# A change to a kernel

A Trainium2 kernel in raw Bass. Each change is traced through the code before it is run; then its result is given, and at the end why.

## The inputs

From the reference program:

~~~python
D_MODEL = 1024
BATCH = 1
SEQ = 256
DEPTH = 2
HEAD_DIM = 64
HEADS_PER_GROUP = 8
DILATION_GROUPS = ((128, 1), (512, 4), (2048, 16))
N_GROUPS = len(DILATION_GROUPS)
ATTN_WIDTH = N_GROUPS * HEADS_PER_GROUP * HEAD_DIM
ATTN_OUT_WIDTH = HEADS_PER_GROUP * HEAD_DIM
CONV_CH = D_MODEL
CONV_WIDTH = 31
D_FF = ((8 * D_MODEL // 3 + 255) // 256) * 256
IN_WIDTH = 3 * ATTN_WIDTH + 2 * CONV_CH + 2 * D_MODEL
ROPE_THETA = 10000.0
Q_BLOCK = 128
EPS = 1e-6
NEG = -1e30
RNN_WIDTH = 1024
RNN_BLOCKS = 16
RNN_CONV = 4
LRU_C = 8.0
NSA_HEADS = 16
NSA_KV_HEADS = 4
GQA_REP = NSA_HEADS // NSA_KV_HEADS
CMP_BLOCK = 32
CMP_STRIDE = 16
CMP_HIDDEN = 128
SLC_BLOCK = 64
SLC_TOPK = 4
WINDOW = 256
Q_CHUNK = 64
FORCE_BONUS = 1.0e4
ROPE_THETA_2 = 500000.0
ROPE_DIM = HEAD_DIM // 4
SC_WIDTH = D_MODEL
SC_CONV = 3
D_FF_2 = 2816
FFN_CONV = 3
NEG_2 = -1e30
AB_SPLITS = (RNN_WIDTH, RNN_WIDTH, NSA_HEADS * HEAD_DIM) + (NSA_KV_HEADS * HEAD_DIM,) * 6 + (3 * NSA_HEADS,)
def setup_inputs(seed=0):
    out = dict(first_inputs(seed))
    for name, value in second_inputs(seed + 1).items():
        if name != "x":
            out[name + "_2"] = value
    return out
def setup_inputs(seed=0):
    import zlib
    import numpy as np
    out = dict(_drawn_inputs(seed))
    spreads = {}
    factors = {'ffn1_norm': 2.679,
     'mix_norm': 3.199,
     'q_norm': 8.0,
     'k_norm': 8.0,
     'conv_ln_g': 2.694,
     'ffn2_norm': 3.201,
     'norm_ffn_post_2': 3.105,
     'lru_b_r_2': 8.0,
     'lru_b_i_2': 8.0,
     'cmp_pe_k_2': 45.493,
     'cmp_pe_v_2': 8.0,
     'sc_conv_b_2': 6.031,
     'ffn_conv_b_2': 3.492}
    for name, (base, spread) in spreads.items():
        noise = np.random.default_rng([zlib.crc32(name.encode()), seed]).standard_normal(out[name].shape)
        drawn = base * np.exp(spread * noise) if base else spread * noise
        out[name] = __import__('jax').numpy.asarray(drawn.astype(out[name].dtype))
    for name, factor in factors.items():
        out[name] = (out[name] * factor).astype(out[name].dtype)
    return out
~~~

## The kernel

This version passes the check below. Parts that the changes do not touch are left out, as marked.

~~~python
import math
from contextlib import ExitStack
import numpy as np
import concourse.bass as bass
from concourse import mybir
ALU = mybir.AluOpType
ACT = mybir.ActivationFunctionType
F32 = mybir.dt.float32
F32R = mybir.dt.float32r
X_AXIS = mybir.AxisListType.X
P = 128
D_MODEL = 1024
SEQ = 256
DEPTH = 2
KT = D_MODEL // P
TT = SEQ // P
D_FF = 2816
FT = D_FF // P
HD = 64
# ... lines 20 to 22 left out
QT = GROUPS * GT
# ... lines 24 to 27 left out
NSA_HEADS = 16
NSA_KV = 4
# ... lines 30 to 45 left out
class Count:
    def __init__(self):
        self.count, self.now, self.per, self.before = {}, None, {}, {}
    def next(self, sem, k=1):
        self.count[sem.name] = n = self.count.get(sem.name, 0) + k
        return n if self.now is None else self.now * self.per[sem.name] + n
# ... lines 52 to 57 left out
        self.before = {name: self.count.get(name, 0) for name in self.per}
    def turned(self, number):
# ... lines 60 to 64 left out
def vector_columns():
# ... lines 66 to 74 left out
            n += width
    for name, width in (("c", KT), ("rnn_conv_w", KT * RNN_TAPS), ("rnn_conv_b", KT), ("b_r", KT), ("b_i", KT),
                        ("lam", KT), ("sc_conv_w", KT * SHORT_TAPS), ("sc_conv_b", KT), ("pe_k", CMP_BLOCK // 2),
                        ("pe_v", CMP_BLOCK // 2), ("wk2", P), ("wv2", HD)):
        at[name, 0] = n
        n += width
# ... lines 81 to 88 stand in the diff
                      ("cmp0", N_CMP), ("cmp1", N_CMP), ("seen0", 1), ("seen1", 1),
# ... lines 90 to 96 stand in the diff
    t = {}
    eye = np.eye(P, dtype=np.float64)
    t["identity"] = eye
    t["mean_all"] = np.full((P, P), 1.0 / D_MODEL)
    head = np.kron(np.eye(P // HD), np.ones((HD, HD)))
    t["mean_head"] = head / HD
    def rotation(half):
        r = np.zeros((HD, HD))
        for d in range(half):
            r[d + half, d] = -1.0
            r[d, d + half] = 1.0
        return r
    rot, rot16 = rotation(HD // 2), rotation(HD // 8)
    t["rot"] = np.kron(np.eye(2), rot)
    t["rot16"] = np.kron(np.eye(2), rot16)
    for par in range(2):
# ... lines 113 to 115 left out
        t[f"rotdup{par}"] = np.kron(pick, np.concatenate([rot16] * 2, 1))
# ... lines 117 to 122 left out
    half = HD // 8
    inv = np.power(np.float32(500000.0), -np.arange(half, dtype=np.float32) / np.float32(half))
    ang = (pos[:, None] * inv[None, :]).astype(np.float32).astype(np.float64)
    c, s = np.ones((HD, SEQ)), np.zeros((HD, SEQ))
    c[:2 * half] = np.tile(np.cos(ang).T, (2, 1))
    s[:2 * half] = np.tile(np.sin(ang).T, (2, 1))
    t["cos16"], t["sin16"] = np.tile(c, (2, 1)), np.tile(s, (2, 1))
    for q in range(TT):
# ... lines 131 to 144 left out
    t["one"] = np.ones((P, 1))
    t["eps"] = np.full((P, 1), EPS)
    return np.concatenate([t[n] for n in TABLES], 1).astype(np.float32)
def build(nc, x_in, weights, vecs_in, tables_in, bv_in, mod_in, out):
    with ExitStack() as ctx:
        def sb(name, *shape, dt=F32):
            return ctx.enter_context(nc.sbuf_tensor(name, [P, *shape], dt))
        def sem(name):
            return ctx.enter_context(nc.semaphore(name))
        x = sb("x", KT, SEQ)
# ... lines 155 to 160 stand in the diff
        h_hi = sb("h_hi", KT, SEQ, dt=F32R)
        h_lo = sb("h_lo", KT, SEQ, dt=F32R)
        vecs = sb("vecs", N_VEC)
        tabs = sb("tabs", N_TAB)
        gate_a = sb("gate_a", 2, SEQ)
        hid_hi = sb("hid_hi", 2, SEQ, dt=F32R)
        hid_lo = sb("hid_lo", 2, SEQ, dt=F32R)
        fpad = sb("fpad", 2, SHORT_TAPS - 1 + SEQ)
        mod_w = sb("mod_w_buf", MOD_BUF, TILE)
        modv = sb("modv", DEPTH, MOD_PARTS, KT)
        c_act = sb("c_act", KT, P // 4)
        mod_rows = sb("mod_rows", 2 * P)
        decay = sb("decay", KT)
        tiny = sb("tiny", 8, KT)
        nmax = sb("nmax", 2 * TT * NSA_HEADS)
        rsum = sb("rsum", 2 * TT * NSA_HEADS)
        rrec = sb("rrec", 2 * TT * NSA_HEADS)
        ARENA = 20750
        arena = sb("arena", ARENA)
# ... lines 180 to 194 left out
        vt = take(TT, QT * P)
# ... lines 196 to 201 left out
        y_tm = kf[:, 0:GT, :].rearrange("p a b -> p (a b)").rearrange("p (a b) -> p a b", a=TT)
        gmix = qf[:, 0:KT, :]
        q_root = nmax[:, TT * GH:TT * GH + QT * 2 * TT]
# ... lines 205 to 213 left out
        vsw = take(2, TT, NSA_KV * HD)
        glog = take(TT, 3 * NSA_HEADS)
# ... lines 216 to 235 left out
        y2t = it.rearrange("p a b -> p (a b)").rearrange("p (a b) -> p a b", a=TT)
# ... lines 237 to 239 left out
        bank = [ctx.enter_context(nc.psum_tensor(f"bank{i}", [P, 512], F32)) for i in range(8)]
        UP = 4
        def half(b, k):
            return bank[b][:, k * SEQ:(k + 1) * SEQ]
        def two(ap):
            return ap.rearrange("p (a b) -> p a b", a=2)
        def tab(name):
            at, width = TABLES[name]
            return tabs[:, at:at + width]
# ... lines 249 to 251 left out
        def rows(ap, n):
            return ap[:, None, :].broadcast_to([P, n, ap.shape[-1]])
        def cols(ap, n):
            return ap[:, :, None].broadcast_to([P, ap.shape[1], n])
# ... lines 256 to 267 left out
        hi_ready = sem("weight_high_parts_ready")
        lo_ready = [sem(f"weight_low_part_ready{i}") for i in range(SPLIT)]
        w_used = sem("weight_tiles_used")
        pair_full = sem("pair_in_psum")
        pair_free = [sem(f"pair_bank_free{i}") for i in range(2)]
        dve_link = sem("dve_result_written")
        act_link = sem("act_result_written")
# ... lines 275 to 280 stand in the diff
        x_ready = sem("x_tiles_updated")
        y_pair = sem("mixer_output_pair_taken")
        y_down = sem("ffn_output_bank_taken")
        gate_ready = sem("activated_gate_ready")
        gate_copied = sem("gate_tile_copied")
        gate_convolved = sem("gate_tile_convolved")
# ... lines 287 to 363 left out
        units = TT * GH
        LN_MEAN, LN_VAR = 2, 4
        nsa_units = TT * NSA_HEADS
        @block.sync
        def _(sp):
            w = Count()
            sp.dma_start(x[:, :, :], x_in).then_inc(x_loaded, 16)
            sp.dma_start(tabs[:, 0:NORM_TAB], tables_in[:, 0:NORM_TAB]).then_inc(x_loaded, 16)
            sp.dma_start(vecs[:, :], vecs_in).then_inc(vecs_loaded, 16)
            for n in range(RAW):
                sp.dma_start(w_raw[:, n, :], weights[n]).then_inc(w_full[n], 16)
                if n == SPLIT - 1:
                    sp.dma_start(tabs[:, NORM_TAB:], tables_in[:, NORM_TAB:]).then_inc(tabs_loaded, 16)
# ... lines 377 to 395 left out
        def _(pe):
# ... lines 397 to 400 left out
            def mm(o, lhs, rhs, start=True, stop=True, sig=None, share=False):
                ins = pe.matmul(o, lhs, rhs, start=start, stop=stop, skip_group_check=share)
                if sig is not None:
                    ins.then_inc(sig, 1)
                elif state["release"]:
                    ins.then_inc(w_used, 1)
                    state["release"] = False
                return ins
# ... lines 409 to 416 left out
            def product(o, n, k, hi, lo, first, last, sig=None, share=False):
                at = slice(k * P, k * P + P)
                mm(o, w_hi[:, n, at], hi, first, False, share=share)
                mm(o, w_hi[:, n, at], lo, False, False, share=share)
                mm(o, w_lo[:, n, at], hi, False, last, sig, share)
# ... lines 422 to 428 left out
            def column(o, each=None, sig=None, order=range(KT), hi=h_hi, lo=h_lo):
                n = slot()
                for k, kt in enumerate(order):
                    if each is not None:
                        pe.wait_ge(each, w.next(each))
                    product(o, n, kt, hi[:, kt, :], lo[:, kt, :], k == 0, k == KT - 1,
                            sig if k == KT - 1 else None)
                slot_done()
            def column_pair(each=None, frees="pair", order=range(KT)):
# ... lines 438 to 448 stand in the diff
                    pe.wait_ge(hid_ready, w.next(hid_ready))
                    for m in range(KT):
                        product(half(m // 2, m % 2), n, m, hid_hi[:, par, :], hid_lo[:, par, :],
                                j == 0 and m % 2 == 0, last, down_full if last and m % 2 else None, share=True)
                    slot_done()
                column_pair(h_ready, None)
                if mod:
                    mod_tiles(2)
                column_pair(None, None)
                if mod:
                    mod_cols()
# ... lines 460 to 466 left out
                w.turned((FT - 2) // 2)
                state["tile"], state["pair"] = t0 + 3 * (FT - 2), p0 + FT - 2
                down(FT - 1, (FT - 1) % 2, last=True)
            def token_product(o, tok, kt, n, at, first, last, sig=None):
                mm(o, h_hi[:, kt, tok], w_hi[:, n, at], first, False, share=True)
                mm(o, h_lo[:, kt, tok], w_hi[:, n, at], False, False, share=True)
                mm(o, h_hi[:, kt, tok], w_lo[:, n, at], False, last, sig, share=True)
            def token_pair():
                b = pair_bank()
                for c in range(2):
                    n = slot()
                    for tt in range(TT):
                        for k in range(KT // 2):
                            last = c == 1 and k == KT // 2 - 1
                            token_product(bank[b][:, tt * SEQ:(tt + 1) * SEQ], slice(tt * P, (tt + 1) * P),
                                          c * KT // 2 + k, n, slice(k * SEQ, (k + 1) * SEQ),
                                          (c, tt, k) == (0, 0, 0), last, pair_full if last and tt == TT - 1 else None)
                    slot_done()
            def branch_gates():
                b = pair_bank()
                n = slot()
                for tt in range(TT):
                    for kt in range(KT):
                        token_product(bank[b][:, tt * SEQ:tt * SEQ + 3 * NSA_HEADS], slice(tt * P, (tt + 1) * P), kt, n,
                                      slice(kt * P, kt * P + 3 * NSA_HEADS), (tt, kt) == (0, 0), kt == KT - 1,
                                      pair_full if (tt, kt) == (TT - 1, KT - 1) else None)
                slot_done()
            def turn(o, src, sig=None):
                ins = pe.transpose(o, src, tab("identity"))
                if sig is not None:
                    ins.then_inc(sig, 1)
            def first_mixer(l):
                if l == 0:
                    pe.wait_ge(tabs_loaded, w.next(tabs_loaded, 16))
                for m in range(KT):
                    column_pair(h_ready if m == 0 else None)
                    if m == 0:
                        mod_tiles(2)
                    if m == 1:
                        mod_cols()
                def qk_stats(i):
# ... lines 508 to 513 left out
                    if i < QT // 2:
                        for c in range(2):
                            for qt in range(TT):
                                at = (c * TT + qt) * 2
                                mm(bank[6][:, at:at + 2], sq_buf[:, i % 2, c * SEQ + qt * P:c * SEQ + (qt + 1) * P],
                                   tab("mean_head")[:, 0:P:HD], sig=hm_full if (c, qt) == (1, TT - 1) else None)
                    else:
                        mm(bank[6][:, :], tab("mean_head"), sq_buf[:, i % 2, :], sig=hm_full)
                    mm(bank[7][:, :], tab("rot"), z_buf[:, i % 2, :], sig=rot_full)
                for i in range(QT):
# ... lines 524 to 526 left out
                    if i in (QT // 2, QT - 3):
                        mod_tiles(3, 3)
                mod_tiles(2, 3)
                for i in range(QT // 2):
# ... lines 531 to 533 left out
                    if i == 2:
                        mod_cols(3)
# ... lines 536 to 538 left out
                def scores(u):
                    hd, qt = u // TT, u % TT
# ... lines 541 to 543 left out
                    for g in range(GROUPS):
                        k0, k1 = (0, SEQ) if g == 0 else (qt * P, (qt + 1) * P)
                        at = 0 if g == 0 else SEQ + (g - 1) * P
                        mm(bank[u % 2][:, at:at + k1 - k0],
                           qf[p0:p0 + HD, g * GT + hd // 2, qt * P:(qt + 1) * P],
                           kf[p0:p0 + HD, g * GT + hd // 2, k0:k1], sig=sc_full if g == GROUPS - 1 else None)
# ... lines 550 to 554 left out
                def values(u):
                    hd, qt = u // TT, u % TT
                    pe.wait_ge(pt_ready, w.next(pt_ready))
                    for b, (tt, g) in enumerate(((0, 0), (1, 0), (qt, 1), (qt, 2))):
                        mm(bank[6 + qt][:, hd * HD:(hd + 1) * HD], probs_t[:, u % 2, b * P:(b + 1) * P],
                           vt[:, tt, (g * GH + hd) * HD:(g * GH + hd + 1) * HD], b == 0, b == 3,
# ... lines 561 to 569 left out
                for i in range(KT):
                    column_pair()
                    if i == 1:
                        pe.wait_ge(ytm_ready, w.next(ytm_ready))
                        for qt in range(TT):
                            for b in range(GT):
                                turn(bank[2 + qt][:, b * P:(b + 1) * P], y_tm[:, qt, b * P:(b + 1) * P],
                                     yt_full if (qt, b) == (TT - 1, GT - 1) else None)
                    if i == LN_MEAN:
                        pe.wait_ge(conv_ready, w.next(conv_ready))
                        for kt in range(KT):
                            mm(half(6, 0), tab("mean_all"), conv[:, kt, :], kt == 0, kt == KT - 1,
                               cmean_full if kt == KT - 1 else None)
                    if i == LN_VAR:
                        pe.wait_ge(csq_ready, w.next(csq_ready))
                        for kt in range(KT):
                            mm(half(6, 1), tab("mean_all"), work[:, kt, :], kt == 0, kt == KT - 1,
                               cvar_full if kt == KT - 1 else None)
                    if i in (LN_VAR - 1, KT - 3):
                        mod_tiles(3)
                    if i == KT - 1:
                        mod_tiles(2)
                pe.wait_ge(ya_ready, w.next(ya_ready))
                for i in range(KT // 2):
                    b = pair_bank()
                    n = slot()
                    for c in range(2):
                        for kt in range(GT):
                            product(half(b, c), n, c * GT + kt, h_hi[:, kt, :], h_lo[:, kt, :], kt == 0,
                                    kt == GT - 1, pair_full if (c, kt) == (1, GT - 1) else None)
                    slot_done()
                mod_cols()
# ... lines 602 to 606 left out
            def mod_tiles(count, b=7):
                for _ in range(count):
                    n = state["mod"]
                    part, kt = divmod(n, KT)
                    state["mod"] += 1
                    if n == 0:
                        pe.wait_ge(c_ready, w.next(c_ready))
                    if kt == 0 and part:
                        pe.wait_ge(mod_ready, w.next(mod_ready))
                    pe.wait_ge(mod_w_full[n % MOD_BUF], w.next(mod_w_full[n % MOD_BUF], 16))
                    blocks = mod_w[:, n % MOD_BUF, :].rearrange("p (h j c) -> p j h c", h=2, j=4)
                    for j in range(4):
                        rows = slice(j * P // 4, (j + 1) * P // 4)
                        mm(bank[b][rows, 0:2 * P].rearrange("p (h c) -> p h c", h=2), c_act[:, kt, :], blocks[:, j],
                           kt == 0, kt == KT - 1, mod_w_used if j == 3 else None)
                    if kt == KT - 1:
                        pe.wait_ge(mod_w_used, n + 1)
                        pe.sem_inc(mod_row_full, 1)
            def mod_cols(b=7):
                pe.wait_ge(mod_row_taken, w.next(mod_row_taken))
                for h in range(2):
                    mm(bank[b][:, 2 * P + 4 * h:2 * P + 4 * h + 4], mod_rows[:, h * P:(h + 1) * P], tab("pick"),
                       sig=mod_col_full if h else None)
            def recurrent_nsa_mixer():
                column_pair(h_ready)
                mod_tiles(2)
                column_pair()
                mod_cols()
                column_pair()
                column_pair()
                for kind in range(2):
                    for g in range(NSA_KV):
                        mm(half(2 * kind + g // 2, g % 2), tab(f"dup{g % 2}"),
                           zk[:, kind, (g // 2) * SEQ:(g // 2 + 1) * SEQ],
                           sig=kdup_full if g == NSA_KV - 1 else None)
                column_pair()
                column_pair()
                def q_rotated(i):
                    if i >= 2:
                        pe.wait_ge(qrot_free, w.next(qrot_free))
                    mm(bank[6 + i % 2][:, :], tab("rot16"), qn[:, 2 * i:2 * i + 2, :].rearrange("p a b -> p (a b)"),
                       sig=qrot_full)
                def k_rotated(kind):
                    for g in range(NSA_KV):
                        src = zk[:, kind, (g // 2) * SEQ:(g // 2 + 1) * SEQ]
                        mm(half(g // 2, g % 2), tab(f"dup{g % 2}"), src)
                        mm(half(2 + g // 2, g % 2), tab(f"rotdup{g % 2}"), src,
                           sig=kr_full if g == NSA_KV - 1 else None)
# ... lines 655 to 675 left out
                for m in range(KT):
                    b = pair_bank()
                    product(half(b, 0), r_slot, m, h_hi[:, m, :], h_lo[:, m, :], True, True)
                    product(half(b, 1), i_slot, m, h_hi[:, m, :], h_lo[:, m, :], True, True, pair_full)
# ... lines 680 to 682 left out
                for kind in range(2):
                    for t in range(2):
# ... lines 685 to 687 left out
                        for k in range(KT):
# ... lines 689 to 691 left out
                            product(bank[b][:, at:at + (N_CMP + 1) * NSA_KV], n, k,
# ... lines 693 to 695 left out
                                    share=True)
# ... lines 697 to 700 left out
                mm(bank[6][:, 0:NSA_KV * N_CMP], vec("wk2", 0, 0, P), hk)
                pe.wait_ge(hrep_ready, w.next(hrep_ready))
                for g in range(NSA_KV):
                    mm(bank[6][:, HD + g * HD:HD + (g + 1) * HD], hrep[:, g].rearrange("p a b -> p (a b)"),
                       vec("wv2", 0, 0, HD), sig=cmp_full if g == NSA_KV - 1 else None)
# ... lines 706 to 712 left out
                for qt in range(TT):
                    for par in range(2):
                        for k in range(NSA_HEADS // 2):
                            hd = 2 * k + par
                            g, p0 = hd // NSA_REP, HD * par
                            mm(bank[par][:, k * CMP_ROOM:k * CMP_ROOM + N_CMP], q_half(qn, hd, qt),
                               kcmp[p0:p0 + HD, g * N_CMP:(g + 1) * N_CMP],
                               sig=cs_full if (par, k) == (1, NSA_HEADS // 2 - 1) else None)
# ... lines 721 to 728 left out
                    for g in range(NSA_KV):
                        mm(half(6 + g // 2, g % 2), pct[:, g * P:(g + 1) * P],
                           v4[:, g].rearrange("p a b -> p (a b)"), sig=co_full if g == NSA_KV - 1 else None)
                pe.wait_ge(co_free, w.next(co_free))
                def scores(u):
# ... lines 734 to 737 left out
                    for br in range(2):
                        mm(bank[u % 2][:, br * length:(br + 1) * length], q_half(qr, hd, qt),
                           kr[p0:p0 + HD, br, hd // NSA_REP, 0:length], sig=sc_full if br else None)
# ... lines 741 to 746 left out
                def values(u):
# ... lines 748 to 753 left out
                    for br in range(2):
                        for kt in range(qt + 1):
                            at = (r * 2 + br) * HD
                            mm(bank[6 + lot % 2][:, at:at + HD],
# ... lines 758 to 775 left out
                for i in range(KT // 2):
                    column_pair(None, y_pair)
            def short_conv_mixer():
                for m in range(KT):
                    column_pair(h_ready if m == 0 else None)
                for i in range(KT // 2):
                    column_pair(None, vc_sum)
# ... lines 783 to 810 stand in the diff
                mean_squares()
                ffn()
                mean_squares()
            assert state["mod"] == DEPTH * MOD_PARTS * KT
            assert state["tile"] == N_TILES, (state["tile"], N_TILES)
        @block.scalar
        def _(act):
# ... lines 818 to 839 left out
                b = UP + state["pair"] % 2
                state["pair"] += 1
                return b, pair_free[b - UP]
            def squares(src, ready):
                for kt in range(KT):
                    if kt % 2 == 0 and ready is not None:
# ... lines 846 to 852 stand in the diff
                    act.wait_ge(scaled, w.next(scaled))
                    act_f(h_hi[:, kt, :], work[:, kt, :], ACT.Identity,
                          bias=shift[:, kt:kt + 1] if shift is not None else 0.0).then_inc(high_ready, 1)
                w.skip(h_ready, KT)
            def split_high(raw, ready):
                for i in range(0, KT, 2):
                    act.wait_ge(ready, w.next(ready))
                    act_f(h_hi[:, i:i + 2, :], raw[:, i:i + 2, :], ACT.Copy).then_inc(high_ready, 1)
            def ffn_steps(step):
# ... lines 862 to 869 left out
                w.turned(FT // 2 - 1)
# ... lines 871 to 875 left out
            def plain_step(par, t):
                act.wait_ge(pair_full, w.next(pair_full))
                act_f(gate_a[:, par, :], half(UP + par, 0), ACT.Silu).then_inc(gate_ready, 1)
            def conv_step(par, t):
                act.wait_ge(pair_full, w.next(pair_full))
                act_f(fpad[:, par, SHORT_TAPS - 1:], half(UP + par, 0), ACT.Copy).then_inc(gate_copied, 1)
# ... lines 882 to 884 left out
            def heads(count, exponentials, turned, n_turned):
                for u in range(count + 1):
# ... lines 887 to 889 left out
                    if u >= 1:
                        act.wait_ge(pt_full, w.next(pt_full))
                        n = n_turned(u - 1)
                        act_f(turned[:, (u - 1) % 2, 0:n], bank[2 + (u - 1) % 2][:, 0:n], ACT.Copy).then_inc(pt_ready, 1)
            def first_mixer(l):
# ... lines 895 to 897 left out
                for m in range(KT):
                    b, _ = next_pair()
                    act_f(gate_a[:, m % 2, :], half(b, 1), ACT.Sigmoid,
                          bias=vec("b_in", l, KT + m)).then_inc(gate_ready, 1)
                    high_parts(state["tile"] + 2)
                def head_root(i):
                    act.wait_ge(hm_full, w.next(hm_full))
                    if i < QT // 2:
                        act_f(q_root[:, 4 * TT * i:4 * TT * (i + 1)], bank[6][:, 0:4 * TT], ACT.Sqrt, bias=tab("eps")
                              ).then_inc(hm_root, 1)
                    else:
                        act_f(root_buf[:, i % 2, :], bank[6][:, :], ACT.Sqrt, bias=tab("eps")).then_inc(hm_root, 1)
                for i in range(QT):
# ... lines 911 to 916 left out
                    for c in range(2):
                        bias = vec("b_in", l, 2 * KT + 2 * i + c)
                        act_f(z_buf[:, i % 2, c * SEQ:(c + 1) * SEQ], half(b, c), ACT.Identity, bias=bias)
                        ins = act_f(sq_buf[:, i % 2, c * SEQ:(c + 1) * SEQ], half(b, c), ACT.Square, bias=bias)
# ... lines 921 to 927 left out
                def exponential(u):
                    act_f(probs[:, u % 2, :], scores_s[:, u % 2, :], ACT.Exp, bias=nmax[:, u:u + 1],
                          accum_out=rsum[:, u:u + 1]).then_inc(p_ready, 1)
                heads(units, exponential, probs_t, lambda u: 4 * P)
                for i in range(KT):
                    b, free = next_pair()
                    for c in range(2):
                        ins = act_f(gates[:, 2 * i + c, :], half(b, c), ACT.Sigmoid,
                                    bias=vec("b_in", l, 2 * KT + 2 * QT + 2 * i + c))
                    ins.then_inc(free, 1)
                    if i == LN_VAR - 1:
                        act.wait_ge(centred, w.next(centred))
                        act_f(work[:, :, :], conv, ACT.Square).then_inc(csq_ready, 1)
                    if i == LN_VAR:
                        act.wait_ge(cvar_full, w.next(cvar_full))
                        act_f(rinv[:, :], half(6, 1), ACT.Sqrt, bias=tab("eps")).then_inc(croot, 1)
                    if i == LN_VAR + 1:
                        act.wait_ge(cnorm, w.next(cnorm))
                        for kt in range(KT):
                            ins = act_f(work[:, kt, :].rearrange("p (h a l) -> p h a l", h=2, l=2),
                                        conv[:, kt, :].rearrange("p (a h l) -> p h a l", h=2, l=2), ACT.Silu,
                                        scale=vec("conv_ln_g", l, kt), bias=vec("conv_ln_b", l, kt))
                        ins.then_inc(csilu, 1)
                act.wait_ge(yt_full, w.next(yt_full))
                for qt in range(TT):
# ... lines 953 to 955 left out
                act_f(h_hi[:, GT:, :], work[:, GT:, :], ACT.Copy).then_inc(high_ready, 1)
                for i in range(KT // 2):
                    next_pair(1, wait=i == KT // 2 - 1)
                act_f(h_hi[:, 0:GT, :], work[:, 0:GT, :], ACT.Copy).then_inc(high_ready, 1)
# ... lines 960 to 964 left out
            def recurrent_nsa_mixer():
# ... lines 966 to 987 left out
                for m in range(KT):
                    b, free = next_pair(0)
                    act_f(th[:, m, :], half(b, 0), ACT.Sigmoid, bias=vec("b_r", 0, m)).then_inc(act_link, 1)
                    act_f(it[:, m, :], half(b, 1), ACT.Sigmoid, bias=vec("b_i", 0, m)).then_inc(free, 1)
# ... lines 992 to 1004 left out
                act_f(work[:, :, :], th, ACT.Sqrt, scale=-4.0).then_inc(amp_ready, 1)
# ... lines 1006 to 1010 left out
                for kind in range(2):
                    at = kind * SEQ + (N_CMP + 1) * NSA_KV
                    ins = act_f(hb[:, kind:kind + 1], bank[b][:, at:at + 1], ACT.Identity,
                                bias=tiny[:, 6, kind:kind + 1])
                ins.then_inc(act_link, 1)
                act.wait_ge(act_link, w.next(act_link))
                for kind, o, ready in ((0, hk, hk_ready), (1, hv, hv_ready)):
                    at = kind * SEQ + NSA_KV
                    src = bank[b][:, at:at + NSA_KV * N_CMP].rearrange("p (n g) -> p g n", g=NSA_KV)
                    act_f(o.rearrange("p (g n) -> p g n", g=NSA_KV), src, ACT.Gelu_apprx_tanh,
                          bias=hb[:, kind:kind + 1]).then_inc(ready, 1)
# ... lines 1022 to 1024 left out
                for qt in range(TT):
# ... lines 1026 to 1029 left out
                def exponentials(u):
                    length = (u // NSA_HEADS + 1) * P
                    for br in range(2):
                        k = 2 * u + br
                        ins = act_f(p2[:, u % 2, br * length:(br + 1) * length],
                                    s2[:, u % 2, br * length:(br + 1) * length], ACT.Exp, bias=nmax[:, k:k + 1],
# ... lines 1036 to 1044 left out
            def short_conv_mixer():
                for m in range(KT):
                    b, _ = next_pair()
                    act_f(gate_a[:, m % 2, :], half(b, 0), ACT.Copy).then_inc(gate_copied, 1)
# ... lines 1049 to 1066 left out
            for r in range(2):
                for k in range(0, KT, 4):
                    ins = act_f(x[:, k:k + 4, :].rearrange("p k (a h l) -> p h k a l", h=2, l=2)[:, r],
                                work[:, k:k + 4, r * P:(r + 1) * P].rearrange("p k (a l) -> p k a l", l=2), ACT.Copy)
# ... lines 1071 to 1081 left out
        def _(dve):
# ... lines 1083 to 1085 left out
            def first_vectors():
# ... lines 1087 to 1094 left out
                v.reciprocal(s, s).then_inc(dve_link, 1)
# ... lines 1096 to 1132 left out
            def skip_pairs(n, tiles=2):
                for _ in range(n):
                    next_pair(tiles, False)
            def h_low(kt, shift=0.0, done=h_ready):
                dve.wait_ge(high_ready, w.next(high_ready))
                v.scalar_tensor_tensor(h_lo[:, kt, :], work[:, kt, :], shift, h_hi[:, kt, :].bitcast(F32),
# ... lines 1139 to 1156 stand in the diff
                    ins = v.scalar_tensor_tensor(o[:, kt, :], x[:, kt, :], gain[:, kt:kt + 1], rinv[:, :],
                                                 ALU.mult, ALU.mult)
                    if l or kt % 2:
                        ins.then_inc(scaled if l else x_ready, 1)
            def split_low(raw, done):
                for kt in range(KT):
                    if kt % 2 == 0:
                        dve.wait_ge(high_ready, w.next(high_ready))
                    v.tensor_tensor(h_lo[:, kt, :], raw[:, kt, :], h_hi[:, kt, :].bitcast(F32), ALU.subtract
# ... lines 1166 to 1175 stand in the diff
                for kt in range(0, KT, 2):
                    ins = v.tensor_tensor(x[:, kt:kt + 2, :], x[:, kt:kt + 2, :], work[:, kt:kt + 2, :], ALU.add)
                    if done is x_ready or kt == KT - 2:
                        ins.then_inc(done, 1)
            def hidden(par):
                g, b = gate_a[:, par, :], UP + par
                dve.wait_ge(gate_ready, w.next(gate_ready))
                v.tensor_tensor(hid_hi[:, par, :], g, half(b, 1), ALU.mult)
                v.tensor_tensor(g, g, half(b, 1), ALU.mult).then_inc(dve_link, 1)
# ... lines 1185 to 1201 left out
            def ffn_steps(l=None, mod=False):
# ... lines 1203 to 1217 left out
                w.turned(FT // 2 - 1)
# ... lines 1219 to 1237 left out
            def depthwise(taps, src, dst, weight, bias):
                for m0 in range(0, KT, 2):
                    v.memset(tiny[:, 7, :], 0.0).then_inc(dve_link, 1)
                    dve.wait_ge(dve_link, w.next(dve_link))
                    for k in range(taps):
                        for m in (m0, m0 + 1):
# ... lines 1244 to 1247 left out
                            if k == 0:
                                ins = v.tensor_scalar(dst[:, m, :], src[:, m, k:k + SEQ], tap, bias(m),
# ... lines 1250 to 1256 left out
            def first_mixer(l):
# ... lines 1258 to 1267 left out
                for m in range(KT):
# ... lines 1269 to 1271 left out
                    for r in range(2):
                        at = slice(r * P, (r + 1) * P)
                        ins = v.scalar_tensor_tensor(
                            tokens[:, r], half(b, 0)[:, at].rearrange("p (a l) -> p a l", l=2), vec("b_in", l, m),
# ... lines 1276 to 1286 left out
                def q_or_k(i):
                    gain, dst = ("q", qf) if i < QT // 2 else ("k", kf)
# ... lines 1289 to 1292 left out
                    else:
                        dve.wait_ge(hm_root, w.next(hm_root))
                        v.reciprocal(root, root)
                    low_parts(state["tile"] + 2)
                    dve.wait_ge(rot_full, w.next(rot_full))
                    v.scalar_tensor_tensor(two(t2), two(bank[7][:, :]), vec(gain + "_gain_swapped", l, g),
                                           rows(tab("sin"), 2), ALU.mult, ALU.mult).then_inc(rot_free, 1)
                    v.scalar_tensor_tensor(two(z), two(z), vec(gain + "_gain", l, g), rows(tab("cos"), 2),
# ... lines 1301 to 1316 left out
                v.reciprocal(q_root, q_root).then_inc(dve_link, 1)
# ... lines 1318 to 1321 left out
                for i in range(QT // 2):
                    b, free = next_pair(2 if i else 0)
                    v.tensor_tensor(vt[:, :, i * SEQ:(i + 1) * SEQ], two(bank[b][:, :]),
                                    rows(v_bias[:, i * SEQ:(i + 1) * SEQ], TT), ALU.add).then_inc(free, 1)
# ... lines 1326 to 1330 left out
                for u in range(units):
                    dve.wait_ge(sc_full, w.next(sc_full))
                    hd, qt = u // TT, u % TT
                    for g, (a0, a1) in enumerate(((0, 2 * P), (2 * P, 3 * P), (3 * P, 4 * P))):
                        at = (g * GT + hd // 2) * 2 * TT + qt * 2 + hd % 2
                        ins = v.scalar_tensor_tensor(scores_s[:, u % 2, a0:a1], bank[u % 2][:, a0:a1],
                                                     q_root[:, at:at + 1], tab(f"mask{qt}")[:, a0:a1],
# ... lines 1338 to 1345 left out
                v.reciprocal(rrec[:, 0:units], rsum[:, 0:units]).then_inc(dve_link, 1)
                dve.wait_ge(dve_link, w.next(dve_link))
                for qt in range(TT):
                    share = rrec[:, 0:units].rearrange("p (h t) -> p t h", t=TT)[:, qt]
                    ins = v.tensor_tensor(y_tm[:, qt, :].rearrange("p (h d) -> p h d", h=GH),
                                          bank[6 + qt][:, :].rearrange("p (h d) -> p h d", h=GH),
                                          cols(share, HD), ALU.mult)
                ins.then_inc(ytm_ready, 1)
                some_taps(TAPS_GATES)
                for i in range(1, KT):
# ... lines 1356 to 1359 left out
                    if i == LN_MEAN:
                        dve.wait_ge(cmean_full, w.next(cmean_full))
                        v.tensor_tensor(conv, conv, half(6, 0)[:, None, :].broadcast_to([P, KT, SEQ]), ALU.subtract
                                        ).then_inc(centred, 1)
                    if i == LN_VAR:
                        dve.wait_ge(croot, w.next(croot))
                        v.reciprocal(rinv[:, :], rinv[:, :]).then_inc(dve_link, 1)
                        dve.wait_ge(dve_link, w.next(dve_link))
                        v.tensor_tensor(conv, conv, rows(rinv[:, :], KT), ALU.mult).then_inc(cnorm, 1)
                dve.wait_ge(yt_full, w.next(yt_full))
                for qt in range(TT):
# ... lines 1371 to 1376 left out
                v.tensor_tensor(h_lo[:, GT:, :], work[:, GT:, :], h_hi[:, GT:, :].bitcast(F32), ALU.subtract
# ... lines 1378 to 1419 left out
            def recurrent_nsa_mixer():
# ... lines 1421 to 1441 left out
                def rotate_q(i):
                    dve.wait_ge(qrot_full, w.next(qrot_full))
                    t = two(rtmp[:, i % 2, :])
                    v.tensor_tensor(t, two(bank[6 + i % 2][:, :]), rows(tab("sin16"), 2), ALU.mult).then_inc(qrot_free, 1)
# ... lines 1446 to 1456 left out
                for kind in range(2):
                    skip_pairs(2)
                    dve.wait_ge(kr_full, w.next(kr_full))
                    for b in range(2):
# ... lines 1461 to 1463 left out
                        v.tensor_tensor(o, two(bank[b][:, :]), rows(tab("cos16"), 2), ALU.mult).then_inc(dve_link, 1)
# ... lines 1465 to 1490 left out
                v.tensor_tensor(it, it, work[:, :, :], ALU.mult).then_inc(dve_link, 1)
# ... lines 1492 to 1520 left out
                for qt in range(TT):
# ... lines 1522 to 1538 left out
                    v.reciprocal(rc, sm).then_inc(dve_link, 1)
                    dve.wait_ge(dve_link, w.next(dve_link))
                    gate = glog[:, qt, :].rearrange("p (h b) -> p b h", b=3)[:, 0]
                    v.scalar_tensor_tensor(rc, rc, tab(f"seen{qt}"), gate, ALU.mult, ALU.mult).then_inc(dve_link, 1)
# ... lines 1543 to 1550 left out
                dve.wait_ge(co_free, w.next(co_free, TT))
                def add_branches(lot):
# ... lines 1553 to 1555 left out
                    v.reciprocal(rrec[:, k0:k0 + n], rsum[:, k0:k0 + n]).then_inc(dve_link, 1)
# ... lines 1557 to 1572 left out
                for u in range(nsa_units):
# ... lines 1574 to 1577 left out
                    v.scalar_tensor_tensor(s, bank[u % 2][:, 0:2 * length].rearrange("p (b k) -> p b k", b=2), SCALE,
                                           rows(tab(f"causal{qt}"), 2), ALU.mult, ALU.add).then_inc(sc_free, 1)
# ... lines 1580 to 1775 left out
~~~

## The check

Each version is built for the chip and then run in the instruction-level simulator with its race detector on. The run must end, and the outputs must be finite and agree with the reference within bounds. A version can fail by a data race, a semaphore race, a deadlock, NaN or inf, wrong values, a read of memory that it has not written, or a refusal by the build. The simulator fills memory that was never written with NaN and refuses most reads of bytes that still belong to an earlier tile.

## Change 1, to the kernel above

~~~diff
--- before.py
+++ after.py
@@ -81,8 +81,8 @@
     return at, n
 VEC, N_VEC = vector_columns()
 TABLES, N_TAB = {}, 0
-for _name, _width in (("mean_all", P), ("one", 1), ("eps", 1),
-                      ("identity", P), ("mean_head", P), ("rot", P), ("rot16", P),
+for _name, _width in (("mean_all", P), ("one", 1), ("eps", 1), ("identity", P),
+                      ("mean_head", P), ("rot", P), ("rot16", P),
                       ("dup0", P), ("dup1", P), ("rotdup0", P), ("rotdup1", P),
                       ("cos", SEQ), ("sin", SEQ), ("cos16", SEQ), ("sin16", SEQ),
                       ("mask0", 4 * P), ("mask1", 4 * P), ("causal0", P), ("causal1", 2 * P),
@@ -90,7 +90,7 @@
                       ("own_rep", NSA_REP), ("pick", 4)):
     TABLES[_name] = (N_TAB, _width)
     N_TAB += _width
-NORM_TAB = P + 2
+NORM_TAB = 2 * P + 2
 def residue_order():
     return np.arange(SEQ).reshape(SEQ // 4, 2, 2).transpose(1, 0, 2).reshape(-1)
 def shape_tables():
@@ -155,6 +155,7 @@
         work = sb("work", KT, SEQ)
         work_row = work[:, :, :].rearrange("p k t -> p (k t)")
         rinv = sb("rinv", SEQ)
+        root_tok = sb("root_tok", TT)
         w_raw = sb("w_raw", RAW, TILE)
         w_hi = sb("w_hi", SPLIT, TILE, dt=F32R)
         w_lo = sb("w_lo", SPLIT, TILE, dt=F32R)
@@ -275,6 +276,8 @@
         pool_link = sem("pool_result_written")
         sq_ready = sem("squares_ready")
         stat_full = sem("mean_square_in_psum")
+        recip_ready = sem("reciprocal_root_ready")
+        spread_ready = sem("reciprocal_root_spread_in_psum")
         root_ready = sem("root_ready")
         scaled = sem("tile_scaled_by_rinv")
         h_ready = sem("normed_tile_ready")
@@ -438,11 +441,20 @@
                 b = pair_bank(frees)
                 column(half(b, 0), each, order=order)
                 column(half(b, 1), sig=pair_full, order=order)
-            def mean_squares():
+            def mean_squares(mods=0, turned=False):
                 for kt in range(KT):
                     pe.wait_ge(sq_ready, w.next(sq_ready))
-                    mm(half(6, 0), tab("mean_all"), work[:, kt, :], kt == 0, kt == KT - 1,
-                       stat_full if kt == KT - 1 else None)
+                    for tt in range(TT):
+                        mm(bank[6][:, SEQ + tt:SEQ + tt + 1], work[:, kt, tt * P:(tt + 1) * P],
+                           tab("mean_all")[:, 0:1], (kt, tt) == (0, 0), kt == KT - 1,
+                           stat_full if (kt, tt) == (KT - 1, TT - 1) else None, share=True)
+                mod_tiles(mods)
+                if turned:
+                    mod_cols()
+                pe.wait_ge(recip_ready, w.next(recip_ready))
+                for tt in range(TT):
+                    mm(half(6, 0)[:, tt * P:(tt + 1) * P], root_tok[:, tt:tt + 1].broadcast_to([P, P]), tab("identity"),
+                       sig=spread_ready if tt == TT - 1 else None)
             def ffn(mod=False):
                 def down(j, par, last=False):
                     n = slot()
@@ -783,28 +795,25 @@
                 for i in range(KT // 2):
                     column_pair(bgv_ready if i == 0 else None, y_pair)
             for l in range(DEPTH):
-                mean_squares()
+                mean_squares(2 if l else 0)
                 if l:
-                    mod_tiles(2)
                     mod_cols()
                     mod_tiles(6)
                 ffn(l > 0)
                 mod_tiles(3)
-                mean_squares()
-                mod_tiles(3)
+                mean_squares(2)
+                mod_tiles(1)
                 first_mixer(l)
                 mod_tiles(3)
-                mean_squares()
-                mod_tiles(3)
+                mean_squares(2)
+                mod_tiles(1)
                 ffn(True)
                 mod_tiles(3)
-                mean_squares()
-                mod_tiles(3)
+                mean_squares(2)
+                mod_tiles(1)
             for l in range(DEPTH):
-                mean_squares()
+                mean_squares(2 if l == 0 else 0, l == 0)
                 if l == 0:
-                    mod_tiles(2)
-                    mod_cols()
                     mod_tiles(6)
                 recurrent_nsa_mixer() if l == 0 else short_conv_mixer()
                 mean_squares()
@@ -846,7 +855,7 @@
                         act.wait_ge(ready, w.next(ready))
                     act_f(work[:, kt, :], src[:, kt, :], ACT.Square).then_inc(sq_ready, 1)
                 act.wait_ge(stat_full, w.next(stat_full))
-                act_f(rinv[:, :], half(6, 0), ACT.Sqrt, bias=tab("eps")).then_inc(root_ready, 1)
+                act_f(root_tok[:, :], bank[6][:, SEQ:SEQ + TT], ACT.Sqrt, bias=tab("eps")).then_inc(root_ready, 1)
             def norm(ready, shift):
                 squares(x, ready)
                 for kt in range(KT):
@@ -1139,18 +1148,20 @@
                                        ALU.add, ALU.subtract).then_inc(done, 1)
             def norm(gain, shift=None):
                 dve.wait_ge(root_ready, w.next(root_ready))
-                v.reciprocal(rinv[:, :], rinv[:, :]).then_inc(dve_link, 1)
-                dve.wait_ge(dve_link, w.next(dve_link))
+                v.reciprocal(root_tok[:, :], root_tok[:, :]).then_inc(recip_ready, 1)
+                dve.wait_ge(spread_ready, w.next(spread_ready))
                 for kt in range(KT + 2):
                     if kt < KT:
-                        v.scalar_tensor_tensor(work[:, kt, :], x[:, kt, :], gain[:, kt:kt + 1], rinv[:, :],
+                        v.scalar_tensor_tensor(work[:, kt, :], x[:, kt, :], gain[:, kt:kt + 1], half(6, 0),
                                                ALU.mult, ALU.mult).then_inc(scaled, 1)
                     if kt >= 2:
                         h_low(kt - 2, 0.0 if shift is None else shift[:, kt - 2:kt - 1])
             def final_norm(l):
                 gain = vec("final_norm", l, 0, KT)
                 dve.wait_ge(root_ready, w.next(root_ready))
-                v.reciprocal(rinv[:, :], rinv[:, :]).then_inc(dve_link, 1)
+                v.reciprocal(root_tok[:, :], root_tok[:, :]).then_inc(recip_ready, 1)
+                dve.wait_ge(spread_ready, w.next(spread_ready))
+                v.tensor_copy(rinv[:, :], half(6, 0)).then_inc(dve_link, 1)
                 dve.wait_ge(dve_link, w.next(dve_link))
                 for kt in range(KT):
                     o = x if l == 0 else work
@@ -1166,10 +1177,10 @@
                                     ).then_inc(done, 1)
             def add_normed(gain, done):
                 dve.wait_ge(root_ready, w.next(root_ready))
-                v.reciprocal(rinv[:, :], rinv[:, :]).then_inc(dve_link, 1)
-                dve.wait_ge(dve_link, w.next(dve_link))
+                v.reciprocal(root_tok[:, :], root_tok[:, :]).then_inc(recip_ready, 1)
+                dve.wait_ge(spread_ready, w.next(spread_ready))
                 for kt in range(KT):
-                    ins = v.scalar_tensor_tensor(work[:, kt, :], y[:, kt, :], gain[:, kt:kt + 1], rinv[:, :],
+                    ins = v.scalar_tensor_tensor(work[:, kt, :], y[:, kt, :], gain[:, kt:kt + 1], half(6, 0),
                                                  ALU.mult, ALU.mult)
                 ins.then_inc(dve_link, 1)
                 dve.wait_ge(dve_link, w.next(dve_link))
~~~

### Trace

1. The hunks in order.
   - The table loop is re-wrapped.
   - `NORM_TAB` goes from 130 to 258.
   - `root_tok` [P, 2] F32 is added.
   - Semaphores `recip_ready` and `spread_ready` are added.
   - `mean_squares(mods, turned)` puts token sums in bank 6 columns 256 and 257, runs mod tiles (and `mod_cols` if turned), waits, then spreads the reciprocals over bank 6 columns 0..255.
   - The PE driver redistributes its mod tiles.
   - ACT takes the square root of two columns into `root_tok`.
   - `norm`, `final_norm` and `add_normed` invert `root_tok` and read `half(6, 0)`. `final_norm` copies it to `rinv`.

2. Tables. The order is still mean_all, one, eps, identity, mean_head. Offsets are 0, 128, 129, 130, and identity ends at 258 = `2 * P + 2`. The first DMA, on `x_loaded`, now carries identity. The second starts at 258, so the two are disjoint and complete. Is identity loaded before the first spread? The spread waits `recip_ready`, which follows `root_ready`, whose square root reads `eps` from that same first DMA. The initial `x_loaded` waits are in unprinted lines. They already had to cover `mean_all` and `eps`, which come by that very transfer, so identity arrives under the same completion count.

3. Statistic matmuls. lhsT is `work[:, kt, tt*128:+128]` (K = channel, M = token) and rhs is `mean_all[:, 0:1]`, 1/1024 in each row. Output [128 tokens, 1] sums squares/1024 over 8 kt, the mean square of token tt*128+m.
   - Trip (0,0): start=True clears the bits of bank 6 and writes column 256.
   - Trip (0,1): start=False, column 257 has a clear bit, so it overwrites.
   - Trip (3,0) adds on 256 and (3,1) adds on 257.
   - (7,0) and (7,1) stop; `stat_full` rises on (7,1).

   Does a second start destroy a partial sum? Only one start is issued per group. The Trainium skill's PSUM page gives exactly this idiom, first_mm only on the first matmul in the bank with disjoint columns.

4. Spread. lhsT is `root_tok[:, tt:tt+1].broadcast_to([P, P])`, with lhsT[k,m] = r[k]. rhs is identity. out[m,n] = r[n] on all partitions, at columns tt*128+n. Token order matches `x[:, kt, token]`. Both matmuls start and stop at once. The second clears bits but not data, so columns 0..127 survive. Operands are fp32 in SBUF, and 128 output columns fit a bank.

5. Handshake. ACT waits `stat_full`, writes `root_tok` and increments `root_ready`. DVE waits it, inverts in place and increments `recip_ready`. PE waits it, reads, and increments `spread_ready` on tt=1. MATMULs complete in program order, so tt=0 is finished too. DVE waits `spread_ready`. Each semaphore gains one per call with one wait per call, so the values run 1, 2, 3. Does the next ACT square root overwrite `root_tok` while PE still reads it? It needs the next `stat_full`, from a later matmul on the same PE queue. This one is ordered.

6. Does PE write columns 0..255 while ACT reads 256..257 of the same bank? The spread waits for DVE's reciprocal, which waits for that ACT instruction's own increment. No collision. The mod tiles run in between write bank 7, so they do not touch ACT's read of bank 6.

7. DVE now reads bank 6 for a long time. Who writes it next?
   - `norm`: reads kt=0..7 all precede `h_low(7)` and the last `h_ready`. PE consumers start with a column or pair taking eight `h_ready`. `ffn` and the mixers put those in banks 4 and 5, and bank 6 is used only later.
   - `add_normed`: all eight reads precede the `dve_link` increment and wait. Only then do the adds signal `done`, so squares of the new x cannot reach PE early.
   - `final_norm(0)`: `x_ready` rises after kt=1, while tiles 2..7 remain. PE could then begin the next statistic in bank 6. Here the scaling reads `rinv`, and the `tensor_copy` was completed through `dve_link` first. That copy closes what would otherwise be a bank collision.

8. Removed waits. `norm` and `add_normed` each lose one `dve_link` increment and one wait, so the counter stays balanced. The reciprocal's result is read only by PE, behind `recip_ready`. `final_norm` keeps its increment, on the copy. ACT no longer writes `rinv`. Convolution LayerNorm still writes its own `rinv` from `half(6, 1)` before reading it, with its own waits.

9. Operand rules. `scalar_tensor_tensor` has `x` or `y` in SBUF, a pointer scalar in SBUF and one PSUM tensor, which is within the limit of one PSUM tensor input. The outputs are in SBUF. ACT reads two fp32 PSUM columns. The copy from PSUM is fp32. `root_tok` grows SBUF by 8 bytes a partition before any padding; the total cannot be formed.

10. `w_used` releases. `mm` without a signal spends a pending release. The first statistic matmul is still unsigned, so it releases there, as it did with the old `mean_all` call. By the spread, the flag is already spent.

11. Mod counts, KT = 8. After `ffn`: 3, then 2 inside `mean_squares`, 1 outside, 2 in `first_mixer` = 8. The old split was 3+3+2. Before the second `ffn`: 3+2+1+2 = 8. At an iteration's end: 3+2+1, then 2 at the start of the next = 8, and `mod_cols`. The last phase-1 iteration feeds phase 2 with 6+2. Parts: 4 for l=0, 6 for l=1, 2 in phase 2 = 12. Nothing is lost, and the order against weight slots is unchanged.

12. Can the new `recip_ready` wait form a cycle? Calls with `mods=2` after tile 3 use tiles 3 and 4, with no `mod_ready` wait. In phase 1, l=1, tiles 6 and 7 finish the row before the wait, and `mod_cols` follows the spread. A cycle would need DVE or ACT to require the columns before its root or reciprocal. In phase 2, l=0, `turned` puts `mod_cols` before the wait. A cycle there would need `mod_row_taken` to be raised after the norm. The takers' driver lines are left out, so neither order can be confirmed. The two placements differ although the old PE code had the same sequence at both places, which fits drivers that differ on the taking side. No printed line shows a cycle.

13. Weighing. Values, PSUM bits, bank ordering and counters close on printed lines. The riskiest new access is DVE reading bank 6 while later statistics are prepared. It is closed by `h_ready`, by `add_normed`'s `dve_link` wait, and by `v.tensor_copy(rinv[:, :], half(6, 0))` in `final_norm`. The remaining doubt is a deadlock around `mod_row_taken`. The forecast is that the version passes.

Verdict before the run: it passes the check (chance of passing: 80 in 100).

### Result

The version passed the check.

## Why change 1 passed

A near version failed with a data race:

~~~text
PsumBankConflict: PSUM bank conflict (core 0): PE WRITE(bank6) and the earlier DVE READ(bank6) both use PSUM bank 6, partitions 0-31, and nothing orders them: the earlier instruction is DVE instruction #883 and engine PE is only synchronized with DVE instructions through #877.
[cut]
~~~

From that version to this one:

~~~diff
--- before.py
+++ after.py
@@ -442,5 +442,5 @@
                 column(half(b, 0), each, order=order)
                 column(half(b, 1), sig=pair_full, order=order)
-            def mean_squares(mods=0):
+            def mean_squares(mods=0, turned=False):
                 for kt in range(KT):
                     pe.wait_ge(sq_ready, w.next(sq_ready))
@@ -450,4 +450,6 @@
                            stat_full if (kt, tt) == (KT - 1, TT - 1) else None, share=True)
                 mod_tiles(mods)
+                if turned:
+                    mod_cols()
                 pe.wait_ge(recip_ready, w.next(recip_ready))
                 for tt in range(TT):
@@ -811,7 +813,6 @@
                 mod_tiles(1)
             for l in range(DEPTH):
-                mean_squares(2 if l == 0 else 0)
+                mean_squares(2 if l == 0 else 0, l == 0)
                 if l == 0:
-                    mod_cols()
                     mod_tiles(6)
                 recurrent_nsa_mixer() if l == 0 else short_conv_mixer()
@@ -1161,7 +1162,9 @@
                 v.reciprocal(root_tok[:, :], root_tok[:, :]).then_inc(recip_ready, 1)
                 dve.wait_ge(spread_ready, w.next(spread_ready))
+                v.tensor_copy(rinv[:, :], half(6, 0)).then_inc(dve_link, 1)
+                dve.wait_ge(dve_link, w.next(dve_link))
                 for kt in range(KT):
                     o = x if l == 0 else work
-                    ins = v.scalar_tensor_tensor(o[:, kt, :], x[:, kt, :], gain[:, kt:kt + 1], half(6, 0),
+                    ins = v.scalar_tensor_tensor(o[:, kt, :], x[:, kt, :], gain[:, kt:kt + 1], rinv[:, :],
                                                  ALU.mult, ALU.mult)
                     if l or kt % 2:
~~~

The weak spot is `final_norm(0)`. `if l or kt % 2:` raises `x_ready` after kt=1. ACT can then square the first x tiles, and PE may start the next statistic in bank 6, columns 256 and 257, while DVE still has tiles 2..7 to scale. The rule, from the message and the Trainium skill's PSUM page, is per bank and quadrant, so different columns do not help.

Here `v.tensor_copy(rinv[:, :], half(6, 0)).then_inc(dve_link, 1)` and its wait come first. The scaling then reads `rinv`, so every bank 6 read precedes the first `x_ready`.

The near version scaled straight from `half(6, 0)`. Its message names a DVE read #883 with PE ordered only through #877. If these are kt=7 and kt=1, the gap of six instructions matches a PE that has waited, through ACT's squares, only for the first `x_ready`; the later ones, after kt=3, 5 and 7, come too late for its first statistic matmul. The message does not name the instructions, so this numbering is likely. `norm` may read PSUM directly because its last `h_ready` follows all eight reads and PE takes all eight `h_ready` before it next writes bank 6, and `add_normed` because a `dve_link` wait precedes its adds. The near diff's move of `mod_cols` touches bank 7 and does not bear on this conflict. A separate effect of that move was not run.

On a chip. No chip run of this version is shown, and a pass in the simulator leaves that open.

The trace in hindsight. The forecast was right. Step 7 decided it: it named the early `x_ready`, tiles 2..7 and the copy that closes the collision. Step 8 says "ACT no longer writes `rinv`"; in fact only the norm's square root moved to `root_tok`, while `act_f(rinv[:, :], half(6, 1), ACT.Sqrt, bias=tab("eps"))` still writes it in the mixer, as the step's own next sentence about the convolution LayerNorm implies. Step 2 rested on unprinted `x_loaded` waits and step 12 on unprinted driver lines; its remark that the drivers differ on the taking side was a guess. The pass settles the deadlock doubt around `mod_row_taken` and the open SBUF total for this build. The mod recount holds: 3+2+1+2 = 8, and 4+6+2 = 12 parts.

To carry over. When a scale factor read from SBUF is moved into PSUM, check each per-tile signal raised inside the reading loop: if it lets PE write any column of that bank and quadrant before the last read, for example copy the value out first, or hold that signal back until the last read.
